# A change to a kernel

A Trainium2 kernel in raw Bass. Each change is traced through the code before it is run; then its result is given, and at the end why.

## The inputs

From the reference program:

~~~python
D_MODEL = 2048
BATCH = 1
SEQ = 256
DEPTH = 1
CHUNK = 64
N_MIXERS = 2
EPS = 1e-6
GLA_HEADS = 4
GLA_KEY_WIDTH = D_MODEL // 2
GLA_VAL_WIDTH = D_MODEL
GLA_DK = GLA_KEY_WIDTH // GLA_HEADS
GLA_DV = GLA_VAL_WIDTH // GLA_HEADS
GLA_GATE_RANK = 16
GLA_GATE_TEMP = 16.0
GLA_IN_WIDTH = 2 * GLA_KEY_WIDTH + 2 * GLA_VAL_WIDTH + GLA_GATE_RANK
S5_WIDTH = D_MODEL // 2
S5_GROUP = 16
S5_GROUPS = S5_WIDTH // S5_GROUP
S5_STATE = 64
S5_DT_MIN = 1e-3
S5_DT_MAX = 1e-1
S5_EIG_CLIP = -1e-4
MLP_HIDDEN = 4 * D_MODEL
N_HEADS = 8
HEAD_DIM = 128
ATTN_W = N_HEADS * HEAD_DIM
MOBA_BLOCK = 256
MOBA_TOPK = 3
MOBA_QCHUNK = 64
N_BUCKETS = 32
MAX_DISTANCE = 128
LRU_W = D_MODEL // 2
LRU_BLOCKS = 8
LRU_BW = LRU_W // LRU_BLOCKS
LRU_CONV = 4
LRU_C = 8.0
SC_W = D_MODEL // 2
SC_CONV = 3
D_FF = 4 * D_MODEL
N_BRANCH = 3
IN_SPLITS = (ATTN_W, ATTN_W, ATTN_W, LRU_W, LRU_W, SC_W, SC_W, SC_W, N_BRANCH * D_MODEL)
N_IN = sum(IN_SPLITS)
_drawn_inputs = setup_inputs
def setup_inputs(seed=0):
    out = dict(first_inputs(seed))
    for name, value in second_inputs(seed + 1).items():
        if name != "x":
            out[name + "_2"] = value
    return out
def setup_inputs(seed=0):
    import zlib
    import numpy as np
    out = dict(_drawn_inputs(seed))
    spreads = {}
    factors = {'gla_o_norm': 5.062,
     'mlp_norm': 2.989,
     'norm_mix_g_2': 2.793,
     'gate_b_2': 8.0,
     'rel_table_2': 6.578,
     'lru_ba_2': 64.0,
     'lru_bx_2': 28.693,
     'norm_mlp_g_2': 11.793,
     'final_g_2': 7.798,
     'lru_conv_b_2': 7.747}
    for name, (base, spread) in spreads.items():
        noise = np.random.default_rng([zlib.crc32(name.encode()), seed]).standard_normal(out[name].shape)
        drawn = base * np.exp(spread * noise) if base else spread * noise
        out[name] = __import__('jax').numpy.asarray(drawn.astype(out[name].dtype))
    for name, factor in factors.items():
        out[name] = (out[name] * factor).astype(out[name].dtype)
    return out
~~~

## The kernel

This version passes the check below. Parts that the changes do not touch are left out, as marked.

~~~python
from contextlib import ExitStack, contextmanager
import numpy as np
import concourse.bass as bass
from concourse import mybir
F32 = mybir.dt.float32
F32R = mybir.dt.float32r
ALU = mybir.AluOpType
ACT = mybir.ActivationFunctionType
AX_X = mybir.AxisListType.X
P = 128
T = 256
TT = T // P
D = 2048
KT = D // P
NB = 256
UK = 4
SLOTS = 4
PAIRS = KT // 2
EPS = 1e-6
HEADS, DK, DV, CHUNK = 4, 256, 512, 64
NCH = T // CHUNK
KEYW, VALW, RANK, TEMP = 1024, 2048, 16, 16.0
HID = 4 * D
NCK = HID // D
AH, AD = 8, 128
NBUCKET, MAXDIST = 32, 128
LW, CONV, SCONV = 1024, 4, 3
LKT = LW // P
NEG = -1e30
BW = 3 * P
STREAM = [("gk", 4, 4), ("gv", 8, 4), ("gq", 4, 4), ("gr", 8, 4), ("go", 8, 4), ("m1", 64, 4),
          ("q", 4, 4), ("k", 4, 4), ("v", 4, 4), ("xr", 4, 4), ("scc", 4, 4), ("scx", 4, 4),
          ("br", 4, 4), ("scb", 4, 4), ("mix", 48, 3), ("lo", 8, 4), ("m2", 64, 4)]
BLOCK0, ROUND0 = {}, {}
_b = _u = 0
# ... lines 36 to 39 left out
ROUNDS = _u // SLOTS
MIX_UNITS = (4, 2, 4, 2, 4, 2)
# ... lines 42 to 45 left out
ROWS = {}
# ... lines 47 to 52 left out
ROWS_A = _r
# ... lines 54 to 58 left out
ROWS_B = _r - P
CHUNK_PAIRS = [(0, 1), (0, 2), (0, 3), (1, 2), (1, 3), (2, 3)]
class Steps:
    def __init__(self, eng, sem):
        self.eng, self.sem, self.n, self.count = eng, sem, 0, 0
    def done(self, ins):
        ins.then_inc(self.sem, 1)
        self.n, self.count = self.n + 1, self.count + 1
        self.eng.wait_ge(self.sem, self.n)
    @contextmanager
    def loop(self, lo, hi, per):
        start, count = self.n, self.count
        with self.eng.Fori(lo, hi) as i:
            self.n = start + (i - lo) * per
            yield i
            assert self.count - count == per, (self.count - count, per)
        self.n, self.count = start + (hi - lo) * per, count + (hi - lo) * per
def bucket_rows():
    dist = (T - 1) - np.arange(BW)
    n = np.maximum(dist, 0)
    exact = NBUCKET // 2
    nf = np.maximum(n, 1).astype(np.float32)
    large = exact + (np.log(nf / np.float32(exact)) / np.float32(np.log(MAXDIST / exact))
                     * np.float32(NBUCKET - exact)).astype(np.int32)
    b = np.where(n < exact, n, np.minimum(large, NBUCKET - 1))
    b = np.where(dist < 0, NBUCKET, b)
    return (np.arange(NBUCKET + 1)[:, None] == b[None, :]).astype(np.float32)
def build(nc, a, out, scratch):
    ctx = ExitStack()
    top = [4352]
    def at(name, shape, dt=F32, offset=None):
        size = -(-int(np.prod(shape[1:])) * 4 // 32) * 32
        if offset is None:
            offset = top[0]
            top[0] += size
        return nc.alloc_sbuf_tensor_at(name, shape, dt, offset=offset)
    KB = 1024
    raw = at("raw", [P, SLOTS, UK, NB])
# ... lines 97 to 100 left out
    xres = at("xres", [P, KT, T])
    arena_z = top[0]
    mixs = at("mixs", [P, KT, 2, T], F32R)
    arena_g = top[0]
    ycs = at("ycs", [P, LKT, 2, T], F32R)
    lat = at("lat", [P, LKT, T])
    arena_m = top[0]
    mn = at("mn", [P, LKT, T])
    xtok = at("xtok", [P, TT, D], offset=arena_z)
    vtok = at("vtok", [P, TT, VALW], offset=arena_z)
    kT = at("kT", [P, 8, T], offset=arena_z + 16 * KB)
    qT = at("qT", [P, 8, T], offset=arena_z + 24 * KB)
    osb = at("osb", [P, KT, T], offset=arena_g)
    bias_rows = at("bias_rows", [P, AH, BW], offset=arena_h)
    wgs = at("wgs", [P, KT, 2, P], F32R, offset=arena_h + 12 * KB)
    keys_dec = at("keys_dec", [P, 2, 2, 6, CHUNK], offset=arena_h + 12 * KB)
    scores_sb = at("scores_sb", [P, 2, 2, T], offset=arena_h + 18 * KB)
    osq = at("osq", [P, 4, T], offset=arena_h + 22 * KB)
    wg_raw = at("wg_raw", [P, KT, RANK], offset=arena_h + 28 * KB)
    q2 = at("q2", [P, AH, T], offset=arena_z)
    k2 = at("k2", [P, AH, T], offset=arena_z + 8 * KB)
    v2 = at("v2", [P, TT, AH * AD], offset=arena_z + 16 * KB)
    skew = at("skew", [P, AH, T], offset=arena_z + 24 * KB)
    xc, cc = lat, mn
    attn = at("attn", [P, BW], offset=arena_g)
    attnT = at("attnT", [P, BW], offset=arena_g + 3 * KB // 2)
    gate_a = at("gate_a", [P, 2, T], offset=arena_g + 3 * KB)
    gate_x = at("gate_x", [P, 2, T], offset=arena_g + 5 * KB)
    lru_t = at("lru_t", [P, 2, T], offset=arena_g + 7 * KB)
    lru_a = at("lru_a", [P, 2, T], offset=arena_g + 9 * KB)
    lru_u = at("lru_u", [P, 2, T], offset=arena_g + 11 * KB)
    wax = at("wax", [P, 2, LKT, P], offset=arena_h + 16 * KB)
    ytok = at("ytok", [P, TT, D], offset=arena_z)
    corr = at("corr", [P, 2, 2, T])
    z = at("z", [P, 2, T])
    h = at("h", [P, 2, T])
    fo = at("fo", [P, 2, T])
    xpad = at("xpad", [P, 2, T + CONV - 1])
    sq = at("sq", [P, 2, 2, T])
    ssq = at("ssq", [P, 2, 2, T])
    rstd = at("rstd", [P, T])
    rres = at("rres", [P, T])
    rtmp = at("rtmp", [P, T])
    rcol = at("rcol", [P, TT])
    par = at("par", [P, 2 * P])
    stage = at("stage", [P, 2, P], offset=arena_g + 13 * KB)
    ident = at("ident", [P, P])
    ones = at("ones", [P, P])
    cst = at("cst", [P, 2])
    gmix = at("gmix", [P, KT])
    c8 = at("c8", [P, LKT])
    lam_t = at("lam_t", [P, 3, LKT])
    segm = at("segm", [P, LKT, T], offset=arena_g)
    dec = at("dec", [P, 6, LKT])
    btot = at("btot", [P, NCH, LKT])
    glow = at("glow", [RANK, T], offset=arena_g + 12 * KB)
    wgu = at("wgu", [RANK, KEYW], offset=arena_g + 8 * KB)
    onehot = at("onehot", [NBUCKET + 1, BW], offset=arena_h + 30 * KB)
    table = at("table", [NBUCKET + 1, AH])
    tbc = at("tbc", [NBUCKET + 1, AH, P], offset=arena_h + 24 * KB)
    amax = at("amax", [P, 2])
    asum = at("asum", [P, 2])
    ainv = at("ainv", [P, 2])
    assert top[0] <= 229344, top[0]
    def psum(name, shape):
        return ctx.enter_context(nc.psum_tensor(name, shape, F32))
    acc = psum("acc", [P, 2, 2, 2, T])
    flat = [psum(f"misc{i}", [P, 2 * T]) for i in range(4)]
    M = [m[:].rearrange("p (a b) -> p a b", a=2) for m in flat]
    def sem(name):
        return ctx.enter_context(nc.semaphore(name))
    raw_landed = [sem(f"raw_landed{i}") for i in range(SLOTS)]
    hi_done, lo_done, unit_used = sem("hi_done"), sem("lo_done"), sem("unit_used")
    corr_ready, main_read = sem("corr_ready"), sem("main_read")
    value_ready, hi_ready, split_done = sem("value_ready"), sem("hi_ready"), sem("split_done")
    f_in, f_out = sem("f_in"), sem("f_out")
    sq_ready, ssq_done, norm_mm = sem("sq_ready"), sem("ssq_done"), sem("norm_mm")
    std_done, rstd_done, ssq_clear = sem("std_done"), sem("rstd_done"), sem("ssq_clear")
    x_landed = [sem(f"x_landed{q}") for q in range(4)]
    par_landed, wg_landed, tab_landed = sem("par_landed"), sem("wg_landed"), sem("tab_landed")
    const_done, zero_done, table_ready = sem("const_done"), sem("zero_done"), sem("table_ready")
    gain_landed, par_mm, par_done, x_mm = sem("gain_landed"), sem("par_mm"), sem("par_done"), sem("x_mm")
    bias_mm, bias_copied, bias_out, skew_landed = (sem("bias_mm"), sem("bias_copied"),
                                                   sem("bias_out"), sem("skew_landed"))
    bias_free = sem("bias_free")
    wg_hi, wg_ready, glow_mm, glow_corr, glow_done = (sem("wg_hi"), sem("wg_ready"), sem("glow_mm"),
                                                      sem("glow_corr"), sem("glow_done"))
    gate_mm, gate_abs, gate_min, gate_ln = (sem("gate_mm"), sem("gate_abs"), sem("gate_min"),
                                            sem("gate_ln"))
    rcol_mm, rcol_done = sem("rcol_mm"), sem("rcol_done")
    suffix_done, suffix_exp, dec_diff, dec_done = (sem("suffix_done"), sem("suffix_exp"),
                                                   sem("dec_diff"), sem("dec_done"))
    kd_ready, sc_mm, sc_copied, o_mm, o_copied = (sem("kd_ready"), sem("sc_mm"), sem("sc_copied"),
                                                  sem("o_mm"), sem("o_copied"))
    osum_done, onorm_mm, ostd_done = sem("osum_done"), sem("onorm_mm"), sem("ostd_done")
    qk_mm, attn_max, attn_exp, attn_ready = (sem("qk_mm"), sem("attn_max"), sem("attn_exp"),
                                             sem("attn_ready"))
    at_mm, at_copied, pv_mm, ya_hi, ya_done = (sem("at_mm"), sem("at_copied"), sem("pv_mm"),
                                               sem("ya_hi"), sem("ya_done"))
    qkv_ready, xc_ready, wax_landed = sem("qkv_ready"), sem("xc_ready"), sem("wax_landed")
    ga_mm, gx_mm, ga_act, gx_act = sem("ga_mm"), sem("gx_mm"), sem("ga_act"), sem("gx_act")
    lru_v, lru_s, lru_done, lam_in, lam_out = (sem("lru_v"), sem("lru_s"), sem("lru_done"),
                                               sem("lam_in"), sem("lam_out"))
    y_mm, y_copied, y_scaled, out_done = sem("y_mm"), sem("y_copied"), sem("y_scaled"), sem("out_done")
    act_steps, dve_steps, pool_steps = sem("act_steps"), sem("dve_steps"), sem("pool_steps")
    def prm(name, j=0, n=1):
        r = ROWS[name][0] + j
        return par[:, bass.ds(r, n)] if not isinstance(r, int) else par[:, r:r + n]
    def bc(ap, n=2):
        return ap[:].unsqueeze(1).to_broadcast([P, n, T])
    def kt_of(t, k):
        return t[:, k] if isinstance(k, int) else t[:, bass.ds(k, 1)].squeeze(1)
    def pair(t, i):
        return t[:, bass.ds(2 * i, 2)] if not isinstance(i, int) else t[:, 2 * i:2 * i + 2]
    LAST = BLOCK0["m2"] + 63
    def mlp_walk(loop, name, up, down):
        b0, r0 = BLOCK0[name], ROUND0[name]
        def go(fn, c, p, **kw):
            half = 0 if fn is up else 8
            for g in range(2):
                i = 2 * p + g
                fn(c, i, b0 + 16 * c + half + i, r0 + 16 * c + half + i, g, **kw)
        go(up, 0, 0, first=True)
        with loop(1, 4, "up") as p:
            go(up, 0, p)
        with loop(0, 4, "down") as p:
            go(down, 0, p)
        with loop(1, NCK - 1, "chunk") as c:
            with loop(0, 4, "up") as p:
                go(up, c, p)
            with loop(0, 4, "down") as p:
                go(down, c, p)
        with loop(0, 4, "up") as p:
            go(up, NCK - 1, p)
        go(down, NCK - 1, 0, last=True)
        with loop(1, 3, "last") as p:
            go(down, NCK - 1, p, last=True)
        go(down, NCK - 1, 3, last=True)
    def straight_walk(names, fn):
        for name in names:
            n = next(k for s, k, _ in STREAM if s == name)
            for i in range(n):
                fn(name, i, BLOCK0[name] + i, ROUND0[name] + i, i % 2)
    def mix_walk(loop, fn):
        b0, r0 = BLOCK0["mix"], ROUND0["mix"]
        with loop(1, 5, "mix") as m:
            u = 0
            for s in range(2):
                for j, units in enumerate(MIX_UNITS):
                    g = (6 * s + j) % 2
                    fn(j, 2 * m + (s - 2), b0 + 12 * m + (6 * s + j - 12), r0 - 9 + 9 * m, u, units, g)
                    u += units
    def units_of(round_, first, n):
        return [(round_ + (first + k) // SLOTS, (first + k) % SLOTS) for k in range(n)]
    GLA_A = ["gk", "gv", "gq", "gr"]
    L2_A = ["q", "k", "v", "xr", "scc", "scx", "br", "scb"]
    w_cols = {"gk": ("gla_w_in", KEYW), "gv": ("gla_w_in", 2 * KEYW), "gq": ("gla_w_in", 0),
              "gr": ("gla_w_in", 2 * KEYW + VALW), "go": ("gla_w_out", 0),
              "q": ("w_in_2", 0), "k": ("w_in_2", 1024), "v": ("w_in_2", 2048),
              "xr": ("w_in_2", 3072), "br": ("w_in_2", 4096), "scb": ("w_in_2", 5120),
              "scc": ("w_in_2", 6144), "scx": ("w_in_2", 7168), "lo": ("w_out_2", 0)}
    block = ctx.enter_context(nc.Block())
    @block.sync
    def _(sp):
        def load(w, row, col, rnd, slot, free=False):
            src = w[bass.ds(row, UK * P), bass.ds(col, NB)].rearrange("(t p) n -> p t n", p=P)
            if not free and not (isinstance(rnd, int) and rnd == 0):
                sp.wait_ge(lo_done, SLOTS * (rnd - 1) + slot + 1)
            sp.dma_start(raw[:, slot], src).then_inc(raw_landed[slot], 16)
        def loop(lo, hi, _):
            return sp.Fori(lo, hi)
        def block_load(w, col, rnd):
            for u in range(4):
                load(w, UK * P * u, col, rnd, u)
# ... lines 275 to 280 left out
        sp.dma_start(wgu[:], a["gla_w_gate_up"]).then_inc(wg_landed, 16)
        for name, (r, k) in list(ROWS.items())[1:]:
            sp.dma_start(stage[r % P:r % P + k, r // P], a[name].rearrange("(r p) -> r p", p=P)).then_inc(par_landed, 16)
        def straight(name, i, b, rnd, g):
            if (name, i) == ("gk", 0):
                return
            w, col = w_cols[name]
            block_load(a[w], col + i * NB, rnd)
        straight_walk(GLA_A + ["go"], straight)
        def up(c, i, b, rnd, g, first=False):
            block_load(w_up[0], c * D + i * NB, rnd)
        def down(c, i, b, rnd, g, last=False):
            for u in range(4):
                load(w_up[1], c * D + UK * P * u, i * NB, rnd, u)
        w_up = (a["mlp_w_up"], a["mlp_w_down"])
        mlp_walk(loop, "m1", up, down)
        sp.wait_ge(bias_out, 16)
        sp.wait_ge(o_mm, HEADS)
        for hd in range(AH):
            src = scratch[hd * P * BW + P - 1:hd * P * BW + P - 1 + P * (BW - 1)]
            sp.dma_start(skew[:, hd], src.rearrange("(p n) -> p n", n=BW - 1)[:, 0:T]).then_inc(skew_landed, 16)
        def straight2(name, i, b, rnd, g):
            w, col = w_cols[name]
            block_load(a[w], col + i * NB, rnd)
            if (name, i) == ("k", 0):
                sp.wait_ge(unit_used, SLOTS * ROUND0["q"])
                for k, g in enumerate(("lru_wa_2", "lru_wx_2")):
                    sp.dma_start(wax[:, k], a[g].rearrange("g p n -> p g n")).then_inc(wax_landed, 16)
        straight_walk(L2_A, straight2)
        def mix(j, n, b, rnd, first, units, g):
            slots = units_of(rnd, first, units)
            if j % 2 == 0:
                for k, (r, s) in enumerate(slots):
                    load(a["w_in_2"], UK * P * k, 8192 + (j // 2) * D + n * NB, r, s)
            else:
                w = a[("w_attn_o_2", "w_lru_o_2", "w_sc_o_2")[j // 2]]
                load(w, UK * P, n * NB, *slots[1])
                load(w, 0, n * NB, *slots[0], free=True)
        mix_walk(loop, mix)
        straight_walk(["lo"], straight2)
        w_up = (a["w_mlp_up_2"], a["w_mlp_down_2"])
        mlp_walk(loop, "m2", up, down)
        for j in range(TT):
            for half in range(2):
                sp.wait_ge(y_scaled, 2 * j + half + 1)
                sp.dma_start(out[j * P:(j + 1) * P, half * 1024:half * 1024 + 1024],
                             ytok[:, j, half * 1024:half * 1024 + 1024]).then_inc(out_done, 16)
        sp.wait_ge(out_done, 64)
    @block.gpsimd
    def _(pool):
        own = Steps(pool, pool_steps)
        own.done(pool.memset(ident[:], 0.0))
        pool.affine_select(out=ident[:], in_=ident[:], compare_op=ALU.not_equal, fill=1.0, base=0,
                           pattern=[[-1, P]], channel_multiplier=1).then_inc(const_done, 1)
        pool.memset(ones[:], 1.0).then_inc(const_done, 1)
        pool.memset(cst[:, 0:1], EPS).then_inc(const_done, 1)
        pool.memset(cst[:, 1:2], 1.0).then_inc(const_done, 1)
        for norm in range(5):
            two = norm == 2
            if norm:
                pool.wait_ge(norm_mm, norm)
            own.done(pool.memset(ssq[:], 0.0))
            with pool.Fori(0, PAIRS) as i:
                pool.wait_ge(sq_ready, 8 * norm + i + 1)
                if norm:
                    pool.wait_ge(ssq_done, 8 * norm + i)
                else:
                    pool.wait_ge(ssq_done, i)
                for k in range(1 + two):
                    ins = pool.tensor_tensor(ssq[:, k], ssq[:, k], sq[:, k], ALU.add)
                ins.then_inc(ssq_done, 1)
            if norm == 0:
                pool.memset(wgs[:].bitcast(F32), 0.0).then_inc(zero_done, 1)
                own.done(pool.memset(table[:], NEG))
                pool.memset(xpad[:], 0.0).then_inc(zero_done, 1)
                own.done(pool.memset(segm[:], 1.0))
                first = segm[:].rearrange("p k (c s) -> p k c s", s=CHUNK)[:, :, :, 0:1]
                pool.memset(first, 0.0).then_inc(zero_done, 1)
                pool.wait_ge(zero_done, 3)
                pool.wait_ge(glow_mm, 1)
                pool.memset(scores_sb[CHUNK:P, :, 0, 0:CHUNK], 0.0)
                pool.memset(scores_sb[CHUNK:P, :, 1, P:P + CHUNK], 0.0).then_inc(zero_done, 1)
                pool.wait_ge(zero_done, 4)
    @block.tensor
    def _(pe):
        def loop(lo, hi, _):
            return pe.Fori(lo, hi)
        def gemm(b, units, g, x, ready, k0=0, tokens_out=False, mid=None, before=None, mid_unit=2):
            if not (isinstance(b, int) and b < 2):
                pe.wait_ge(main_read, b - 1)
            for u, (rnd, slot) in enumerate(units):
                if before:
                    before(u)
                pe.wait_ge(lo_done, SLOTS * rnd + slot + 1)
                for s, v in ready(u):
                    pe.wait_ge(s, v)
                for t in range(UK):
                    k = UK * u + t
                    start, stop = k == 0, (u == len(units) - 1 and t == UK - 1)
                    for j in range(2):
                        cols = slice(j * P, j * P + P)
                        if tokens_out:
                            pe.matmul(acc[:, g, j], x[:, k0 + k, 0, cols], wsp[:, slot, t], start=start,
                                      stop=False, skip_group_check=True)
                            ins = pe.matmul(acc[:, g, j, 1], x[:, k0 + k, 1, cols], wsp[:, slot, t, 0],
                                            start=False, stop=stop, skip_group_check=True)
                        else:
                            pe.matmul(acc[:, g, j], wsp[:, slot, t, 0, cols], x[:, k0 + k], start=start,
                                      stop=False, skip_group_check=True)
                            ins = pe.matmul(acc[:, g, j, 1], wsp[:, slot, t, 1, cols], x[:, k0 + k, 0],
                                            start=False, stop=stop, skip_group_check=True)
                ins.then_inc(unit_used, 1)
                if mid and u == mid_unit:
                    mid()
        def norm(n, two=False):
            def run():
                pe.wait_ge(ssq_done, 8 * (n + 1))
                for s, v in {0: [], 1: [(ostd_done, HEADS)], 2: [(std_done, 2)], 3: [(gx_act, 4)]}[n]:
                    pe.wait_ge(s, v)
                for k in range(1 + two):
                    for j in range(2):
                        ins = pe.matmul(M[0][:, k], ones[:], ssq[:, k, j], start=(j == 0), stop=(j == 1),
                                        skip_group_check=True)
                ins.then_inc(norm_mm, 1)
            return run
        def split_upto(base):
            return lambda u: [(split_done, base + 2 * (u + 1))]
        pe.wait_ge(const_done, 2)
        pe.wait_ge(gain_landed, 16)
        pe.transpose(M[3][:, 0, 0:KT], stage[0:KT, 0], ident[0:KT, 0:KT]).then_inc(par_mm, 1)
        def inputs(u):
            for i in ((0, 1, 2, 3, 4), (5, 6), (7,), ())[u]:
                if i % 2 == 0:
                    pe.wait_ge(x_landed[i // 2], 16)
                if i >= 3:
                    pe.wait_ge(value_ready, i - 2)
                for t in range(2):
                    for j in range(TT):
                        k = 2 * i + t
                        ins = pe.transpose(M[i % 3][:, t, j * P:(j + 1) * P], xtok[:, j, k * P:(k + 1) * P], ident[:])
                ins.then_inc(x_mm, 1)
            if u == 3:
                pe.wait_ge(par_landed, 16 * (len(ROWS) - 1))
                pe.wait_ge(par_done, 1)
                pe.transpose(M[3][:, 0, 0:ROWS_A], stage[0:ROWS_A, 0], ident[0:ROWS_A, 0:ROWS_A])
                pe.transpose(M[3][:, 1, 0:ROWS_B], stage[0:ROWS_B, 1], ident[0:ROWS_B, 0:ROWS_B]).then_inc(par_mm, 1)
        def hooks(name, i):
            if name == "gv":
                pe.wait_ge(table_ready, 1)
                if i:
                    pe.wait_ge(bias_copied, i)
                else:
                    pe.wait_ge(gate_min, 2)
                    pe.wait_ge(gate_abs, 2)
                pe.matmul(flat[3][:, 0:BW], tbc[:, i], onehot[:], start=True, stop=True).then_inc(bias_mm, 1)
            if (name, i) == ("gk", 1):
                pe.wait_ge(wg_ready, 1)
                pe.wait_ge(std_done, 1)
                for k in range(KT):
                    pe.matmul(M[1], wgs[:, k, 0], xs[:, k], start=(k == 0), stop=False, skip_group_check=True)
                    ins = pe.matmul(M[1][:, 1], wgs[:, k, 1], xs[:, k, 0], start=False, stop=(k == KT - 1),
                                    skip_group_check=True)
                ins.then_inc(glow_mm, 1)
                pe.wait_ge(rstd_done, 1)
                for j in range(TT):
                    ins = pe.transpose(M[2][:, j, 0:P], rstd[:, j * P:(j + 1) * P], ident[:])
                ins.then_inc(rcol_mm, 1)
            if name == "gk" and i in (2, 3):
                pe.wait_ge(glow_done, 1)
                pe.wait_ge(rcol_done, 1)
                pe.wait_ge(par_done, 2)
                if i == 3:
                    pe.wait_ge(gate_min, 1)
                    pe.wait_ge(gate_abs, 1)
                for f in range(4):
                    ft = 4 * (i - 2) + f
                    ins = pe.matmul(M[2 + f // 2][:, f % 2], wgu[:, ft * P:(ft + 1) * P], glow[:],
                                    start=True, stop=True, skip_group_check=True)
                ins.then_inc(gate_mm, 1)
            step = {"gq": i, "gr": 4 + i}.get(name, 99)
            if 1 <= step <= 4:
# ... lines 462 to 465 left out
                for cs in range(NCH):
                    rows = slice((cs % 2) * CHUNK, (cs % 2) * CHUNK + CHUNK)
                    for ct in range(cs, NCH):
                        for dt in range(2):
# ... lines 470 to 473 left out
                            ins = pe.matmul(M[1][rows, cs // 2, ct * CHUNK:(ct + 1) * CHUNK], keys,
                                            qT[:, 2 * hd + dt, ct * CHUNK:(ct + 1) * CHUNK],
                                            start=(dt == 0), stop=(dt == 1), skip_group_check=True)
                ins.then_inc(sc_mm, 1)
            if 2 <= step <= 5:
# ... lines 479 to 485 left out
                for dv in range(4):
                    vals = slice(hd * DV + dv * P, hd * DV + (dv + 1) * P)
                    pe.matmul(M[2 + dv // 2][:, dv % 2], vtok[:, 0, vals], scores_sb[:, hd % 2, 0], start=True,
                              stop=False, skip_group_check=True)
                    ins = pe.matmul(M[2 + dv // 2][:, dv % 2, P:T], vtok[:, 1, vals], scores_sb[:, hd % 2, 1, P:T],
                                    start=False, stop=True, skip_group_check=True)
                ins.then_inc(o_mm, 1)
            if 3 <= step <= 6:
# ... lines 494 to 497 left out
                for j in range(2):
                    ins = pe.matmul(M[0][:, 0], ones[:], osq[:, j], start=(j == 0), stop=(j == 1),
                                    skip_group_check=True)
                ins.then_inc(onorm_mm, 1)
        def straight(name, i, b, rnd, g):
            mid, before = (norm(0), inputs) if (name, i) == ("gk", 0) else (None, None)
            gemm(b, units_of(rnd, 0, 4), g, xs, split_upto(PAIR0["x1"]), tokens_out=(name == "gv"), mid=mid,
                 before=before, mid_unit=3)
            hooks(name, i)
        straight_walk(GLA_A, straight)
        def out_proj(name, x, base):
            r0, b0 = ROUND0[name], BLOCK0[name]
            with pe.Fori(0, 4) as p:
                for g in range(2):
                    gemm(b0 + 2 * p + g, units_of(r0 + 2 * p + g, 0, 4), g, x, split_upto(base))
        out_proj("go", hs, PAIR0["gr"])
        def mlp(name, x_base, h_base, norm_no, final):
            def up(c, i, b, rnd, g, first=False):
                gemm(b, units_of(rnd, 0, 4), g, xs, split_upto(x_base),
                     mid=norm(norm_no) if first and g == 0 else None)
            def down(c, i, b, rnd, g, last=False):
                gemm(b, units_of(rnd, 0, 4), g, hs, split_upto(h_base + 8 * c))
                if last and final:
                    y_transpose(i)
            mlp_walk(loop, name, up, down)
        def y_transpose(i):
            if isinstance(i, int) and i == 0:
                return
            pe.wait_ge(value_ready, FINAL0 + i)
            if not (isinstance(i, int) and i == 1):
                pe.wait_ge(y_copied, i - 1)
            for t in range(2):
                for j in range(TT):
                    ins = pe.transpose(M[1][:, j, t * P:(t + 1) * P], h[:, t, j * P:(j + 1) * P], ident[:])
            ins.then_inc(y_mm, 1)
        mlp("m1", PAIR0["xm1"], PAIR0["h1"], 1, False)
        def hooks2(name, i):
            if (name, i) == ("k", 0):
# ... lines 536 to 540 left out
            if name not in order:
                return
            s = order[name] + i
            if s < AH:
                pe.wait_ge(qkv_ready, 12)
                if s:
                    pe.wait_ge(attn_max, s)
                pe.matmul(flat[1][:, 0:P], q2[:, s, 0:P], k2[:, s, 0:P], start=True, stop=True, skip_group_check=True)
                pe.matmul(flat[1][:, P:BW], q2[:, s, P:T], k2[:, s, :], start=True, stop=True,
                          skip_group_check=True).then_inc(qk_mm, 1)
            if 1 <= s <= AH:
                pe.wait_ge(attn_ready, s)
# ... lines 553 to 557 left out
            if 2 <= s <= AH + 1:
                hd = s - 2
                pe.wait_ge(at_copied, hd + 1)
                if hd:
                    pe.wait_ge(ya_done, hd)
                pe.matmul(M[3][:, 0], v2[:, 0, hd * AD:(hd + 1) * AD], attnT[:, 0:T], start=True, stop=False,
                          skip_group_check=True)
                pe.matmul(M[3][:, 0, P:T], v2[:, 1, hd * AD:(hd + 1) * AD], attnT[:, T:BW], start=False,
                          stop=True, skip_group_check=True).then_inc(pv_mm, 1)
            if 4 <= s < 12:
                li, kind = (s - 4) // 2, (s - 4) % 2
# ... lines 569 to 574 left out
                for j in range(2):
                    ins = pe.matmul(M[0][:, j], wax[:, kind, 2 * li + j], xc[:, 2 * li + j], start=True, stop=True,
                                    skip_group_check=True)
                ins.then_inc(gx_mm if kind else ga_mm, 1)
        def straight2(name, i, b, rnd, g):
            mid = norm(2, two=True) if (name, i) == ("q", 0) else None
            gemm(b, units_of(rnd, 0, 4), g, xs, split_upto(PAIR0["x2"]), tokens_out=(name == "v"), mid=mid)
            hooks2(name, i)
        straight_walk(L2_A, straight2)
        def mix(j, n, b, rnd, first, units, g):
            if j % 2 == 0:
                gemm(b, units_of(rnd, first, units), g, xs, lambda u: [])
            else:
                x, k0 = ((hs, 0), (hs, LKT), (ycs, 0))[j // 2]
                gemm(b, units_of(rnd, first, units), g, x,
                     lambda u: [(split_done, PAIR0["mix"])] + ([(ya_done, AH)] if j == 1 else []), k0=k0)
        mix_walk(loop, mix)
        out_proj("lo", mixs, PAIR0["mix"])
        mlp("m2", PAIR0["xm2"], PAIR0["h2"], 3, True)
        y_transpose(PAIRS)
        pe.wait_ge(ssq_done, 40)
        for j in range(TT):
            for k in range(2):
                ins = pe.matmul(M[0][:, 0, 2 * j:2 * j + 2], ssq[:, 0, k, j * P:(j + 1) * P], ones[:, 0:2], start=(k == 0),
                                stop=(k == 1), skip_group_check=True)
        ins.then_inc(norm_mm, 1)
    def look_ahead(rnd, first, n):
        return units_of(rnd + 1, first, n)
    def is_past_end(rnd):
        return isinstance(rnd, int) and rnd >= ROUNDS
    @block.scalar
    def _(act):
        own = Steps(act, act_steps)
        PER = {"up": 0, "down": 0, "chunk": 0, "last": 0, "mix": 0}
        def loop(lo, hi, kind):
            return own.loop(lo, hi, PER[kind])
        def split_hi(rnd, slot):
            if is_past_end(rnd):
                return
            act.wait_ge(raw_landed[slot], 16 * (rnd + 1))
            if not (isinstance(rnd, int) and rnd == 0):
                act.wait_ge(unit_used, SLOTS * (rnd - 1) + slot + 1)
            act.activation(wsp[:, slot, :, 0], raw[:, slot], ACT.Copy).then_inc(hi_done, 1)
        def evac(b, rnd, first, n, g):
            ahead = look_ahead(rnd, first, n)
            for r, s in ahead[:-1]:
                split_hi(r, s)
            r, s = units_of(rnd, first, n)[-1]
            act.wait_ge(unit_used, SLOTS * r + s + 1)
            act.activation(corr[:, g], acc[:, g, :, 1], ACT.Copy).then_inc(corr_ready, 1)
            split_hi(*ahead[-1])
        def emit(pair_no, dst, i, src=h):
            act.wait_ge(value_ready, pair_no + 1)
            act.activation(pair(dst, i)[:, :, 0], src[:], ACT.Copy).then_inc(hi_ready, 1)
        def squares(n, i, gain=None):
            if not (n == 0 and isinstance(i, int) and i == 0):
                act.wait_ge(ssq_done, 8 * n + i)
            ins = act.activation(sq[:, 0], pair(xres, i), ACT.Square)
            if gain:
                for j in range(2):
                    ins = act.activation(sq[:, 1, j], kt_of(xres, 2 * i + j), ACT.Square, scale=prm(gain, 2 * i + j))
            ins.then_inc(sq_ready, 1)
        def function(no, func, biases=None):
            act.wait_ge(f_in, no + 1)
            if biases is None:
                act.activation(fo[:], z[:], func).then_inc(f_out, 1)
            else:
                for j in range(2):
                    ins = act.activation(fo[:, j], z[:, j], func, bias=biases[j])
                ins.then_inc(f_out, 1)
        def std(n):
            act.wait_ge(norm_mm, n + 1)
            act.activation(rtmp[:], M[0][:, 0], ACT.Sqrt, scale=1.0 / D, bias=cst[:, 0:1]).then_inc(std_done, 1)
            if n == 2:
                act.wait_ge(rstd_done, 3)
                act.activation(rtmp[:], rstd[:], ACT.Sqrt, scale=1.0 / D, bias=cst[:, 0:1]).then_inc(std_done, 1)
# ... lines 651 to 715 left out
        def gla(name, i, b, rnd, g):
            evac(b, rnd, 0, 4, g)
            if (name, i) == ("gk", 0):
                std(0)
            if name == "gr":
                function(FUN0["gr"] + i, ACT.Sigmoid)
                if i == 0:
                    act.wait_ge(bias_out, 16)
                emit(PAIR0["gr"] + i, hs, i)
            gla_hooks(name, i)
        straight_walk(GLA_A, gla)
        def out_proj(name, pairs0, norm_no):
            with own.loop(0, 4, 0) as p:
                for g in range(2):
                    i = 2 * p + g
                    evac(BLOCK0[name] + i, ROUND0[name] + i, 0, 4, g)
                    emit(pairs0 + i, xs, i)
                    squares(norm_no, i)
        out_proj("go", PAIR0["xm1"], 1)
        def mlp(name, h_base, norm_no, then):
            def up(c, i, b, rnd, g, first=False):
                evac(b, rnd, 0, 4, g)
                if first and g == 0:
                    std(norm_no)
                emit(h_base + 8 * c + i, hs, i, src=z)
            def down(c, i, b, rnd, g, last=False):
                evac(b, rnd, 0, 4, g)
                if last:
                    then(i)
            mlp_walk(loop, name, up, down)
        def to_second(i):
            emit(PAIR0["x2"] + i, xs, i)
            squares(2, i, gain="final_norm")
        mlp("m1", PAIR0["h1"], 1, to_second)
        def l2_hooks(name, i):
            order = {"xr": 0, "scc": 4, "scx": 8, "br": 12}
            if name not in order:
                return
            s = order[name] + i
            if s < AH:
# ... lines 756 to 793 left out
        def second(name, i, b, rnd, g):
            evac(b, rnd, 0, 4, g)
            if (name, i) == ("q", 0):
                std(2)
            if name == "br":
                function(FUN0["br"] + i, ACT.Gelu_apprx_tanh)
                emit(PAIR0["yb"] + i, hs, 4 + i)
            if name == "scb":
                emit(PAIR0["yc"] + i, ycs, i)
            l2_hooks(name, i)
        straight_walk(L2_A, second)
        def mix(j, n, b, rnd, first, units, g):
            evac(b, rnd, first, units, g)
            if j % 2 == 0:
                function(FUN0["gate"] + 3 * n + j // 2, ACT.Sigmoid,
                         [prm("gate_b_2", (j // 2) * KT + 2 * n + k) for k in range(2)])
            if j == 5:
                emit(PAIR0["mix"] + n, mixs, n)
        mix_walk(loop, mix)
        out_proj("lo", PAIR0["xm2"], 3)
        def y_copy(i):
            if isinstance(i, int) and i == 0:
                return
            act.wait_ge(y_mm, i)
            act.activation(ytok[:, :, bass.ds(NB * (i - 1), NB)], M[1], ACT.Copy).then_inc(y_copied, 1)
        def to_output(i):
            act.wait_ge(value_ready, FINAL0 + i + 1)
            squares(4, i)
            y_copy(i)
        mlp("m2", PAIR0["h2"], 3, to_output)
        y_copy(PAIRS)
        act.wait_ge(norm_mm, 5)
        act.activation(rcol[:], M[0][:, 0, 0:4:2], ACT.Sqrt, scale=1.0 / D, bias=cst[:, 0:1]).then_inc(std_done, 1)
    @block.vector
    def _(dve):
        own = Steps(dve, dve_steps)
        UP, DOWN, LASTD, MIX = 2, 2, 2, 8
        PER = {"up": UP, "down": DOWN, "chunk": 4 * UP + 4 * DOWN, "last": LASTD, "mix": MIX}
        def loop(lo, hi, kind):
            return own.loop(lo, hi, PER[kind])
        def split_lo(rnd, slot):
            if is_past_end(rnd):
                return
            dve.wait_ge(hi_done, SLOTS * rnd + slot + 1)
            dve.tensor_tensor(wsp[:, slot, :, 1], raw[:, slot], wsp[:, slot, :, 0].bitcast(F32),
                              ALU.subtract).then_inc(lo_done, 1)
        def take(b, rnd, first, n, g):
            for r, s in look_ahead(rnd, first, n)[:-1]:
                split_lo(r, s)
            dve.wait_ge(corr_ready, b + 1)
            dve.tensor_tensor(z[:], acc[:, g, :, 0], corr[:, g], ALU.add).then_inc(main_read, 1)
            dve.wait_ge(main_read, b + 1)
        def last_split(rnd, first, n):
            split_lo(*look_ahead(rnd, first, n)[-1])
        def emit(pair_no, dst, i, src=h):
            dve.wait_ge(hi_ready, pair_no + 1)
            dve.tensor_tensor(pair(dst, i)[:, :, 1], src[:], pair(dst, i)[:, :, 0].bitcast(F32),
                              ALU.subtract).then_inc(split_done, 1)
            dve.wait_ge(split_done, pair_no + 1)
        def gained(i, gain):
            for j in range(2):
                g = gmix[:, bass.ds(2 * i + j, 1)] if gain == "gmix" else prm(gain, 2 * i + j)
                ins = dve.tensor_scalar(h[:, j], kt_of(xres, 2 * i + j), g, None, ALU.mult)
            ins.then_inc(value_ready, 1)
        def scaled(dst, factor=1.0):
            return dve.scalar_tensor_tensor(out=dst, in0=z[:], scalar=factor, in1=bc(rstd), op0=ALU.mult, op1=ALU.mult)
        dve.wait_ge(par_mm, 1)
        dve.tensor_copy(par[:, 0:KT], M[3][:, 0, 0:KT]).then_inc(par_done, 1)
        dve.wait_ge(par_done, 1)
        for i in range(PAIRS + 1):
            if i < PAIRS:
                dve.wait_ge(x_mm, i + 1)
                dve.tensor_copy(xres[:, 2 * i:2 * i + 2], M[i % 3])
                for j in range(2):
                    ins = dve.tensor_scalar((h, fo)[i % 2][:, j], M[i % 3][:, j], prm("gla_norm", 2 * i + j), None, ALU.mult)
                ins.then_inc(value_ready, 1)
            if i:
                emit(PAIR0["x1"] + i - 1, xs, i - 1, src=(h, fo)[(i - 1) % 2])
            if i and i % 2 == 0:
                split_lo(0, i // 2 - 1)
        def parameters():
            dve.wait_ge(par_mm, 2)
            dve.tensor_copy(par[:, KT:ROWS_A], M[3][:, 0, KT:ROWS_A])
            dve.tensor_copy(par[:, P:P + ROWS_B], M[3][:, 1, 0:ROWS_B]).then_inc(par_done, 1)
            dve.wait_ge(par_done, 2)
            dve.tensor_tensor(gmix[:], prm("final_norm", 0, KT), prm("norm_mix_g_2", 0, KT), ALU.mult)
            own.done(dve.tensor_scalar(lam_t[:, 2], prm("lru_lambda_2", 0, LKT), -1.0, 0.0, ALU.mult, ALU.max))
        def softplus():
            dve.wait_ge(lam_in, 1)
            e, s1, s2 = lam_t[:, 1], lam_t[:, 0], c8[:]
            own.done(dve.tensor_scalar(s1, e, 2.0, None, ALU.add))
            own.done(dve.reciprocal(s1, s1))
            own.done(dve.tensor_tensor(s1, s1, e, ALU.mult))
            own.done(dve.tensor_tensor(s2, s1, s1, ALU.mult))
            own.done(dve.tensor_scalar(e, s2, 1.0 / 15, 1.0 / 13, ALU.mult, ALU.add))
            for k in (11, 9, 7, 5, 3, 1):
                own.done(dve.tensor_tensor(e, e, s2, ALU.mult))
                own.done(dve.tensor_scalar(e, e, 1.0 / k, None, ALU.add))
            own.done(dve.tensor_tensor(e, e, s1, ALU.mult))
            own.done(dve.scalar_tensor_tensor(out=e, in0=e, scalar=2.0, in1=lam_t[:, 2], op0=ALU.mult, op1=ALU.add))
            dve.tensor_scalar(c8[:], e, -8.0, None, ALU.mult).then_inc(lam_out, 1)
        def gla_hooks(name, i):
            if (name, i) == ("gv", 5):
                softplus()
            if (name, i) == ("gk", 0):
                parameters()
                dve.wait_ge(wg_hi, 1)
                dve.tensor_tensor(wgs[:, :, 1, 0:RANK], wg_raw[:], wgs[:, :, 0, 0:RANK].bitcast(F32),
                                  ALU.subtract).then_inc(wg_ready, 1)
            if (name, i) == ("gk", 1):
                dve.wait_ge(glow_corr, 1)
                own.done(dve.tensor_tensor(glow[:], M[1][0:RANK, 0], fo[0:RANK, 0], ALU.add))
                dve.tensor_tensor(glow[:], glow[:], rstd[0:RANK], ALU.mult).then_inc(glow_done, 1)
                dve.wait_ge(rcol_mm, 1)
                dve.tensor_copy(rcol[:], M[2][:, :, 0]).then_inc(rcol_done, 1)
                dve.wait_ge(tab_landed, 32)
                dve.wait_ge(glow_mm, 1)
                for hd in range(AH):
                    ins = dve.tensor_copy(tbc[:, hd], table[:, hd:hd + 1].to_broadcast([NBUCKET + 1, P]))
                ins.then_inc(table_ready, 1)
            if name == "gk" and i in (2, 3):
# ... lines 915 to 926 left out
            if (name, i) == ("gv", 3):
                by = [t[:].rearrange("p k (c s) -> p (k c) s", s=CHUNK) for t in (lat, mn)]
                n = LKT * NCH
                dve.tensor_tensor(by[0], by[1][:, :, CHUNK - 1:CHUNK].to_broadcast([P, n, CHUNK]), by[1],
                                  ALU.subtract).then_inc(suffix_done, 1)
                own.done(dve.tensor_copy(btot[:, 0], mn[:, :, CHUNK - 1]))
# ... lines 933 to 959 left out
        def inv_rms(std_no):
            dve.wait_ge(std_done, std_no)
            dve.reciprocal(rstd[:], rtmp[:]).then_inc(rstd_done, 1)
            dve.wait_ge(rstd_done, std_no)
# ... lines 964 to 990 left out
        def add_residual(i):
            own.done(dve.tensor_tensor(pair(xres, i), pair(xres, i), z[:], ALU.add))
        def out_proj(name, pairs0, gain):
            with own.loop(0, 4, 2) as p:
                for g in range(2):
                    i = 2 * p + g
                    take(BLOCK0[name] + i, ROUND0[name] + i, 0, 4, g)
                    add_residual(i)
                    gained(i, gain)
                    last_split(ROUND0[name] + i, 0, 4)
                    emit(pairs0 + i, xs, i)
        out_proj("go", PAIR0["xm1"], "mlp_norm")
        def mlp(name, h_base, std_no, gain, pairs0):
            def up(c, i, b, rnd, g, first=False):
                take(b, rnd, 0, 4, g)
                if first and g == 0:
                    inv_rms(std_no)
                own.done(scaled(h[:]))
                dve.scalar_tensor_tensor(out=z[:], in0=h[:], scalar=0.0, in1=h[:], op0=ALU.max,
                                         op1=ALU.mult).then_inc(value_ready, 1)
                last_split(rnd, 0, 4)
                emit(h_base + 8 * c + i, hs, i, src=z)
            def down(c, i, b, rnd, g, last=False):
                take(b, rnd, 0, 4, g)
                add_residual(i)
                if last:
                    if pairs0 == FINAL0 and not (isinstance(i, int) and i == 0):
                        dve.wait_ge(y_mm, i)
                    gained(i, gain)
                last_split(rnd, 0, 4)
                if last and pairs0 != FINAL0:
                    emit(pairs0 + i, xs, i)
            mlp_walk(loop, name, up, down)
        mlp("m1", PAIR0["h1"], 2, "gmix", PAIR0["x2"])
        def l2_hooks(name, i):
# ... lines 1026 to 1031 left out
            if name not in order:
                return
            s = order[name] + i
            if s < AH:
# ... lines 1036 to 1070 left out
        def conv(dst, j, width, weight, shift, bias=None):
            for k in range(width):
# ... lines 1073 to 1082 left out
                if k < width - 1:
                    own.done(ins)
            return ins
        def second(name, i, b, rnd, g):
            take(b, rnd, 0, 4, g)
# ... lines 1088 to 1158 left out
        mix_walk(loop, mix)
        out_proj("lo", PAIR0["xm2"], "norm_mlp_g_2")
        mlp("m2", PAIR0["h2"], 5, "final_g_2", FINAL0)
        dve.wait_ge(std_done, 6)
        own.done(dve.reciprocal(rcol[:], rcol[:]))
        dve.wait_ge(y_copied, PAIRS)
        for j in range(TT):
            for half in range(2):
                part = ytok[:, j, half * 1024:half * 1024 + 1024]
                dve.tensor_scalar(part, part, rcol[:, j:j + 1], None, ALU.mult).then_inc(y_scaled, 1)
    return ctx
NAMES = ["x", "gla_norm", "gla_w_in", "gla_w_gate_up", "gla_b_gate", "gla_o_norm", "gla_w_out", "mlp_norm",
         "mlp_w_up", "mlp_w_down", "final_norm", "norm_mix_g_2", "w_in_2", "gate_b_2", "rel_table_2", "w_attn_o_2",
         "lru_conv_w_2", "lru_conv_b_2", "lru_wa_2", "lru_ba_2", "lru_wx_2", "lru_bx_2", "lru_lambda_2", "w_lru_o_2",
         "sc_conv_w_2", "w_sc_o_2", "w_out_2", "norm_mlp_g_2", "w_mlp_up_2", "w_mlp_down_2", "final_g_2"]
def kernel(**inputs):
    import concourse.bacc as bacc
    from concourse.bass_utils import run_bass_kernel_spmd
    nc = bacc.Bacc("TRN2", target_bir_lowering=False, num_devices=1,
                   dynamic_dma_scratch_size=4096)
    arrays, aps = {}, {}
# ... lines 1180 to 1189 left out
    for name, v in arrays.items():
        aps[name[3:]] = nc.dram_tensor(name, v.shape, mybir.dt.from_np(v.dtype), kind="ExternalInput").ap()
    out = nc.dram_tensor("out_dram", (T, D), F32, kind="ExternalOutput").ap()
    scratch = nc.dram_tensor("bias_scratch", (AH * P * BW,), F32, kind="Internal").ap()
    with build(nc, aps, out, scratch):
        pass
    r = run_bass_kernel_spmd(nc, [arrays], core_ids=[0])
    return r.results[0]["out_dram"].reshape(1, T, D)
~~~

## The check

Each version is built for the chip and then run in the instruction-level simulator with its race detector on. The run must end, and the outputs must be finite and agree with the reference within bounds. A version can fail by a data race, a semaphore race, a deadlock, NaN or inf, wrong values, a read of memory that it has not written, or a refusal by the build. The simulator fills memory that was never written with NaN and refuses most reads of bytes that still belong to an earlier tile.

## Change 1, to the kernel above

~~~diff
--- before.py
+++ after.py
@@ -162,6 +162,8 @@
     asum = at("asum", [P, 2])
     ainv = at("ainv", [P, 2])
     assert top[0] <= 229344, top[0]
+    warm = at("warm", [P, 4096], F32R, offset=arena_z + 16 * KB)
+    warm_far = at("warm_far", [P, P], F32R, offset=arena_m)
     def psum(name, shape):
         return ctx.enter_context(nc.psum_tensor(name, shape, F32))
     acc = psum("acc", [P, 2, 2, 2, T])
@@ -202,6 +204,7 @@
     lru_v, lru_s, lru_done, lam_in, lam_out = (sem("lru_v"), sem("lru_s"), sem("lru_done"),
                                                sem("lam_in"), sem("lam_out"))
     y_mm, y_copied, y_scaled, out_done = sem("y_mm"), sem("y_copied"), sem("y_scaled"), sem("out_done")
+    warm_set = sem("warm_set")
     act_steps, dve_steps, pool_steps = sem("act_steps"), sem("dve_steps"), sem("pool_steps")
     def prm(name, j=0, n=1):
         r = ROWS[name][0] + j
@@ -329,6 +332,8 @@
     @block.gpsimd
     def _(pool):
         own = Steps(pool, pool_steps)
+        pool.memset(warm[:, 0:2048].bitcast(F32), 0.0).then_inc(warm_set, 1)
+        pool.wait_ge(warm_set, 1)
         own.done(pool.memset(ident[:], 0.0))
         pool.affine_select(out=ident[:], in_=ident[:], compare_op=ALU.not_equal, fill=1.0, base=0,
                            pattern=[[-1, P]], channel_multiplier=1).then_inc(const_done, 1)
@@ -405,6 +410,28 @@
             return run
         def split_upto(base):
             return lambda u: [(split_done, base + 2 * (u + 1))]
+        pe.wait_ge(warm_set, 2)
+        def apart(lo, n, size, odd):
+            return warm[:, lo:lo + 2 * n].rearrange("p (g h s) -> p g h s", h=2, s=size)[:, :, odd]
+        def warm_up(weights, moving, n=512, m=P, backwards=False):
+            for i in range(8):
+                to = acc[0:m, 1, i % 2].rearrange("p a b -> p (a b)")[:, 0:n]
+                if backwards:
+                    to = to[:, ::-1]
+                pe.matmul(to, weights, moving, start=(i < 2), stop=(i > 5), skip_group_check=True)
+        plain, wide = warm[:, 0:P], warm[:, 1024:1536]
+        warm_up(plain, wide)
+        warm_up(plain, wide)
+        warm_up(plain, warm[:, 1024:1280], n=256)
+        warm_up(plain, wide[:, ::-1], backwards=True)
+        for size in (4, 8, 16, 32, 64, 128):
+            warm_up(plain, apart(1024, 512, size, 0))
+        warm_up(warm[:, 0:2 * P:2], wide)
+        warm_up(warm[:, 0:4 * P:4], wide)
+        warm_up(warm_far[:], wide)
+        warm_up(warm[:, 0:64], wide, m=64)
+        warm_up(plain, warm[:, 1024:2048:2])
+        warm_up(plain, warm[:, 1024:1028].unsqueeze(1).to_broadcast([P, P, 4]))
         pe.wait_ge(const_done, 2)
         pe.wait_ge(gain_landed, 16)
         pe.transpose(M[3][:, 0, 0:KT], stage[0:KT, 0], ident[0:KT, 0:KT]).then_inc(par_mm, 1)
@@ -857,6 +884,8 @@
             ins.then_inc(value_ready, 1)
         def scaled(dst, factor=1.0):
             return dve.scalar_tensor_tensor(out=dst, in0=z[:], scalar=factor, in1=bc(rstd), op0=ALU.mult, op1=ALU.mult)
+        dve.memset(warm_far[:].bitcast(F32), 0.0)
+        dve.memset(warm[:, 2048:4096].bitcast(F32), 0.0).then_inc(warm_set, 1)
         dve.wait_ge(par_mm, 1)
         dve.tensor_copy(par[:, 0:KT], M[3][:, 0, 0:KT]).then_inc(par_done, 1)
         dve.wait_ge(par_done, 1)
~~~

### Trace

1. The diff, hunk by hunk.
 - Allocation: `warm` [P, 4096] F32R at `arena_z + 16 * KB`, and `warm_far` [P, 128] F32R at `arena_m`. `top[0]` does not move.
 - Semaphore: a new `warm_set`.
 - Pool: a memset of `warm[:, 0:2048]` with an increment of `warm_set`, then `wait_ge(warm_set, 1)`.
 - Tensor: `wait_ge(warm_set, 2)`, then 16 calls of `warm_up`, each with 8 matmuls into `acc[0:m, 1, i % 2]`.
 - Vector: a memset of `warm_far` with no increment, then a memset of `warm[:, 2048:4096]` with an increment of `warm_set`.

2. Bytes of `warm`. 4096 × 4 = 16 KB, so it spans arena_z + 16 KB to arena_z + 32 KB. `mixs` is 16·2·256·4 = 32 KB, so `arena_g` is arena_z + 32 KB and `warm` ends exactly there. `xtok` is 2·2048·4 = 16 KB from arena_z and ends where `warm` starts. Is the input load overwritten? The ranges touch and do not overlap. The later names over `warm` are `kT` (+16 KB), `qT` (+24 KB), `v2`, `skew`, and `mixs` itself.

3. Bytes of `warm_far`. `ycs` takes 16 KB and `lat` takes 8 KB, so `arena_m` is arena_g + 24 KB. `warm_far` is the first 512 bytes of `mn`. `stage` ends at arena_g + 14 KB, `wgu` at +12 KB, `glow` at +13 KB and `osb` at +16 KB. `segm` covers +0 to +8 KB. None of these reaches +24 KB. No printed startup write touches `mn`.

4. Who writes what the matmuls read?
 - `plain` is 0:128 and `wide` is 1024:1536.
 - `apart(1024, 512, size, 0)` slices 1024:2048 and views it as g = 512/size, h = 2, s = size. At size 4 it is [P, 128, 4] and at size 128 it is [P, 4, 128], 512 elements each time.
 - `warm[:, 0:2 * P:2]` ends below 256 and `warm[:, 0:4 * P:4]` below 512. Each has 128 columns.
 - `warm[:, 1024:2048:2]` has 512 elements. The broadcast repeats four elements 128 times, again 512.

 Every index is below 2048, so the Pool memset writes all of them. `warm_far` comes from the Vector memset.

5. Does the Tensor wait cover both writers? `warm_set` gets one increment from Pool and one from Vector, 2 in total. `pe.wait_ge(warm_set, 2)` needs both. The `warm_far` memset has no increment of its own, but the next Vector memset carries one. The Trainium skill (PSUM page) calls VectorE's queue strict FIFO, and the VectorE page says the next op does not start until the pipe empties, while warning that the drain is not a data-visibility fence. Its measured stale cases are reads on the same engine. Here the reader waits on a later instruction's completion semaphore, and the later memset streams 2048 elements. The printed kernel relies on the same ordering when it attaches one increment to the last `tbc` copy. No missing order is shown here.

6. The Pool wait. In program order:
 `pool.memset(warm[:, 0:2048].bitcast(F32), 0.0).then_inc(warm_set, 1)`
 `pool.wait_ge(warm_set, 1)`
 In the Vector block, before any wait:
 `dve.memset(warm[:, 2048:4096].bitcast(F32), 0.0).then_inc(warm_set, 1)`
 Which increment satisfies the threshold of 1? The semaphore starts at 0.
 - Schedule one: Pool finishes first, the value is 1, and the wait passes on Pool's own memset.
 - Schedule two: Vector finishes first, the value is 1, and the wait passes while Pool's memset is still running.

 No earlier semaphore joins the two engines. Vector's first printed wait is `par_mm`, after its memsets, and Pool has none before its memset. The value 1 therefore does not identify one producer. That is a wait that different increments can meet, present on every schedule as an unordered pair.

7. Does that ambiguity damage data? Pool next writes `ident` through `own.done`, then `ones` and `cst`, and none of them is in `warm`. Tensor waits for 2, not 1. The numbers stay right either way, so the fault concerns the semaphore only. The check runs a race detector and lists semaphore races as failures.

8. Do existing counters share the shape, which would make it harmless? `const_done`, `zero_done`, `ssq_done` and `pool_steps` are incremented by Pool in the printed lines, and `lo_done`, `main_read` and `split_done` by Vector. `par_landed` and `tab_landed` count DMAs. `par_landed` is awaited at `16 * (len(ROWS) - 1)`, the sum of the printed loop, so no partial value is used. No printed wait shows a partial threshold over two engines' unordered increments. The new wait differs.

9. PSUM. `acc[:, g, j]` is 2·256 fp32, one 2 KiB bank. The warm-up uses g = 1, j = 0 and 1, alternating by `i % 2`. Trips 0 and 1 have `start`, trips 2 to 5 have neither flag, and trips 6 and 7 have `stop`. Each bank gets one start, so neither group clears the other's bits. With m = 64 the start covers quadrants 0 and 1, which are the ones written. Does the residue reach block 1? Its gemm begins with `start = k == 0` on the full `acc[:, 1, j]`, which overwrites all 512 columns. No other engine touches those banks until `corr_ready` of block 1. The operands are zeros, so nothing non-finite arises.

10. Reuse of the SBUF bytes. The later `kT`, `qT` and `mn` values derive from gemm or gate matmuls issued after the warm-up on Tensor. The Trainium skill states that matmuls start and complete in program order, so a later `unit_used` or `gate_mm` implies that the warm-up reads are over. The exact writer lines in `gla_hooks` are left out. The printed value chain through `take` gives that order.

11. Legality. The moving count is 512 or 256, the outputs fit one bank, and the stationary side has 128 or 64 columns. Both memsets go through F32 views into SBUF, as `wgs` does. The reversed slices `wide[:, ::-1]` and `to[:, ::-1]` and the strided F32R weights are unusual. The Trainium skill gives a negative column step as allowed for fast weight load, but does not say what applies to a reversed F32R moving operand or PSUM output. Several moving views have three dimensions against a two-dimensional output of equal count. No printed line refutes or proves a refusal, so a build risk remains.

12. Hang. Both increments of `warm_set` come before any dependence on Tensor, so 2 is always reached. Pool's wait of 1 is always met. No cycle appears.

13. Ranking. The certain finding is step 6: `pool.wait_ge(warm_set, 1)` can be met by Pool's or by Vector's increment, with nothing between them. It sits at the start of the run, before any gemm. The possible finding is a refusal of a reversed or strided operand, which would come earlier but rests on no printed rule. The data paths in steps 4, 5, 9 and 10 close. The forecast is a semaphore race reported at `warm_set`.

Verdict before the run: it fails with a semaphore race (chance of passing: 14 in 100).

### Result

The version failed with a semaphore race.

~~~text
SemaphoreRace: Pool (I-2230) waits for semaphore $187 warm_set >= 1, which can be met by Pool (I-2228) (incremented it to 1) and also by DVE (I-14457) (incremented it to 2): on hardware the wait may pass after either.
~~~

## Trying a fix

Step 6 found this: Pool's I-2228 and DVE's I-14457 both increment warm_set ($187), and Pool's I-2230 waits for only 1. Pool's memset needs a semaphore of its own, which keeps its wait; Tensor must then wait for one increment of each.

~~~diff
--- before.py
+++ after.py
@@ -205,5 +205,5 @@
                                                sem("lam_in"), sem("lam_out"))
     y_mm, y_copied, y_scaled, out_done = sem("y_mm"), sem("y_copied"), sem("y_scaled"), sem("out_done")
-    warm_set = sem("warm_set")
+    warm_set, warm_low = sem("warm_set"), sem("warm_low")
     act_steps, dve_steps, pool_steps = sem("act_steps"), sem("dve_steps"), sem("pool_steps")
     def prm(name, j=0, n=1):
@@ -333,6 +333,6 @@
     def _(pool):
         own = Steps(pool, pool_steps)
-        pool.memset(warm[:, 0:2048].bitcast(F32), 0.0).then_inc(warm_set, 1)
-        pool.wait_ge(warm_set, 1)
+        pool.memset(warm[:, 0:2048].bitcast(F32), 0.0).then_inc(warm_low, 1)
+        pool.wait_ge(warm_low, 1)
         own.done(pool.memset(ident[:], 0.0))
         pool.affine_select(out=ident[:], in_=ident[:], compare_op=ALU.not_equal, fill=1.0, base=0,
@@ -411,5 +411,6 @@
         def split_upto(base):
             return lambda u: [(split_done, base + 2 * (u + 1))]
-        pe.wait_ge(warm_set, 2)
+        pe.wait_ge(warm_low, 1)
+        pe.wait_ge(warm_set, 1)
         def apart(lo, n, size, odd):
             return warm[:, lo:lo + 2 * n].rearrange("p (g h s) -> p g h s", h=2, s=size)[:, :, odd]
~~~

Each semaphore now has one producer and one increment, so every wait on it has one meaning, and Tensor still waits for both engines. No wait depends on Tensor, so no cycle arises. One more semaphore is allocated after number 187, which leaves room below 256. The remaining risk is a fault the first one hid, such as the reversed or strided operands or a left-out line that uses the same SBUF bytes early. Chance of passing: 87 in 100.

The patched version passed the check.

The run confirms that the reported race is gone and that no second fault stood behind it in the check; the patched version was not run on a chip. The patch cures the fault: each semaphore has one producer, Pool keeps its wait, and Tensor still waits for both engines. It gives up no part of the warm-up, and no other printed place needs mending. The only order it adds is the one that Pool's wait was written for: Pool now always waits for its own memset, where before Vector's increment could let it pass early. The three hunks only work together.

## Why change 1 failed

The message gives the deciding rule: a wait that either of two unordered increments can meet is refused. Before the change no semaphore in the printed lines had that shape. Pool's own waits at the start went through `own.done`, on `pool_steps`, which Pool alone increments. Tensor's wait for 2 needed both increments and was not named.

By the code, a chip's data would likely be unharmed by this pair. Pool's next writes go to `ident`, `ones` and `cst`, outside `warm`, and Tensor still waits for both memsets. The wait's early passing is real, but no access depends on it (not run on a chip).

The trace in hindsight. Step 6 decided it: it set the threshold of 1 against both increments and found no order between them. Step 7 correctly kept the damage to the semaphore.

Step 9 has a false line: "No other engine touches those banks until `corr_ready` of block 1". The Scalar engine reads `acc[:, g, :, 1]` in the very instruction that raises `corr_ready`. Its guard is `act.wait_ge(unit_used, SLOTS * r + s + 1)`, met by the block's own matmuls, so the banks stay safe.

Step 11 says "Both memsets" where the diff adds three, one on Pool and two on Vector. All three go through F32 views, so its point holds.

Step 10 rested partly on left-out lines of `gla_hooks`. The patched version settles, for the build and the simulator, the step 11 doubt about reversed and strided operands.

To carry over. When more than one engine or DMA increments a semaphore, test every wait on it, the producer's own included. An increment that the wait did not count is safe when it is ordered after the wait, or after the increments that the wait counted. If it is ordered after neither and the wait can also be met by it, the threshold does not say which producer finished.
